# A change to a kernel

A Trainium2 kernel in raw Bass. Each change is traced through the code before it is run; then its result is given, and at the end why.

## The inputs

From the reference program:

~~~python
D_MODEL = 1024
BATCH = 1
SEQ = 1024
DEPTH = 1
HEAD_DIM = 64
ATTN_HEADS = 8
ATTN_KV_HEADS = 2
ATTN_GROUP = ATTN_HEADS // ATTN_KV_HEADS
RET_HEADS = 8
ATTN_WIDTH = ATTN_HEADS * HEAD_DIM
KV_WIDTH = ATTN_KV_HEADS * HEAD_DIM
RET_WIDTH = RET_HEADS * HEAD_DIM
MIX_WIDTH = ATTN_WIDTH + RET_WIDTH
IN_PROJ = ATTN_WIDTH + 2 * KV_WIDTH + 4 * RET_WIDTH
WINDOW = 128
BLOCK = 128
RET_CHUNK = 128
ROPE_THETA = 10000.0
D_FF = -(-8 * D_MODEL // (3 * 256)) * 256
EPS = 1e-6
NEG_INF = -1e30
DIL_GROUPS = ((128, 1), (512, 4), (2048, 16))
N_GROUPS = 3
HEADS_PER_GROUP = 4
N_ATTN_HEADS = N_GROUPS * HEADS_PER_GROUP
ATTN_W = N_ATTN_HEADS * HEAD_DIM
ATTN_OUT_W = HEADS_PER_GROUP * HEAD_DIM
BLK = 128
SGU_CHUNK = 128
SGU_GROUPS = 4
SGU_W = 512
SGU_GROUP_W = SGU_W // SGU_GROUPS
N_BRANCH = 2
IN_W = 3 * ATTN_W + 2 * SGU_W + N_BRANCH * D_MODEL
MEM_LEN = 256
MEM_HEADS = 4
MEM_HEAD_DIM = 128
MEM_W = MEM_HEADS * MEM_HEAD_DIM
D_FF_2 = -(-8 * D_MODEL // (3 * 256)) * 256
def setup_inputs(seed=0):
    out = dict(first_inputs(seed))
    for name, value in second_inputs(seed + 1).items():
        if name != "x":
            out[name + "_2"] = value
    return out
def setup_inputs(seed=0):
    import zlib
    import numpy as np
    out = dict(_drawn_inputs(seed))
    spreads = {}
    factors = {'q_norm_w': 8.0,
     'k_norm_w': 8.0,
     'attn_sink': 8.0,
     'ret_norm_w': 6.138,
     'ffn_norm_w': 3.774,
     'g_mix_2': 6.577,
     'b_gate_2': 4.126,
     'g_sgu_2': 8.0,
     'g_cross_2': 8.0,
     'g_mem_2': 8.0,
     'g_ffn_2': 13.162}
    for name, (base, spread) in spreads.items():
        noise = np.random.default_rng([zlib.crc32(name.encode()), seed]).standard_normal(out[name].shape)
        drawn = base * np.exp(spread * noise) if base else spread * noise
        out[name] = __import__('jax').numpy.asarray(drawn.astype(out[name].dtype))
    for name, factor in factors.items():
        out[name] = (out[name] * factor).astype(out[name].dtype)
    return out
~~~

## The kernel

This version passes the check below. Parts that the changes do not touch are left out, as marked.

~~~python
from contextlib import ExitStack
import numpy as np
import concourse.bass as bass
from concourse import mybir
F32 = mybir.dt.float32
F32R = mybir.dt.float32r
ACT = mybir.ActivationFunctionType
ALU = mybir.AluOpType
AX = mybir.AxisListType
P = 128
S = 1024
D = 1024
KT = D // P
# ... lines 14 to 20 left out
U_Q1, U_K1, U_V1, U_RK, U_RV, U_RQ, U_RG = 0, 4, 5, 6, 10, 14, 18
# ... lines 22 to 45 left out
def ffn_tables():
    done, slot, freed, piece = {}, {}, [], {}
    n = 0
    for kind, b in SEQ:
# ... lines 50 to 72 left out
DONE, SLOT, FREED, PIECE, N_DONE = ffn_tables()
# ... lines 74 to 78 left out
V_N1, V_F1, V_GMIX, V_GCROSS, V_GMEM, V_GFFN, V_GFIN = (8 * i for i in range(7))
V_BGATE = 56
V_QN, V_KN = 72, 73
# ... lines 82 to 128 left out
class Count:
    def __init__(self, sem, n=0):
        self.sem, self.n, self.reg, self.per = sem, n, None, 0
# ... lines 132 to 142 left out
    uses, seen = [], [0] * 6
# ... lines 144 to 154 left out
def program(nc, xT, memT, ws, vec, cst, rope, bias, wsp, bsg, outT):
    ctx = ExitStack()
    uses = stage_bank_uses()
    def sem(name):
        return ctx.enter_context(nc.semaphore(name))
    with ctx:
        def sb(stack, name, shape, dt=F32):
            return stack.enter_context(nc.sbuf_tensor(name, shape, dt))
        with ExitStack() as st:
            XH = sb(st, "XH", [P, KT, S], F32R)
            XL = sb(st, "XL", [P, KT, S], F32R)
        with ExitStack() as st:
            CST2 = sb(st, "CST2", [P, NCONST - C_DIF1])
            DT = sb(st, "DT", [P, 2, 4, P])
# ... lines 169 to 174 stand in the diff
            KZ = sb(st, "KZ", [P, 2, 8, 64])
            QX = sb(st, "QX", [P, 2, 2, 4, P])
            SI = sb(st, "SI", [P, 2, 2, 4, P])
        sb(ctx, "moving_place", [P, 2 * KT * S])
        WRAW = sb(ctx, "WRAW", [P, 2, 1024])
# ... lines 180 to 185 stand in the diff
        XX = sb(ctx, "XX", [P, 2048])
        STAT = sb(ctx, "STAT", [P, 96])
        with ExitStack() as st:
            RK = sb(st, "RK", [P, 4, S])
            RV = sb(st, "RV", [P, NB, 512])
            RQ = sb(st, "RQ", [P, 4, S])
            RG = sb(st, "RG", [P, 4, S])
# ... lines 193 to 195 left out
            ROPE = sb(st, "ROPE", [P, 2, S])
# ... lines 197 to 200 left out
        with ExitStack() as st:
            H = sb(st, "H", [P, KT, S])
# ... lines 203 to 244 left out
        PS = ctx.enter_context(nc.psum_tensor("PS", [P, 8, HALF], F32))
        SB, OB, MB = 4, 6, 7
        IDENT, BD, ONES = (CST[:, c:c + P] for c in (C_ID, C_BD, C_ONE))
        def v(col, n=1):
            return VEC[:, col:col + n]
        def half(h):
            return slice(h * HALF, (h + 1) * HALF)
# ... lines 252 to 254 left out
        vec_in, x_in, rope_in, mask_in, cst2_in, xr_in = map(sem, ("vec_in", "x_in", "rope_in", "mask_in", "cst2_in", "xr_in"))
        x_in2, bias_in0, bias_in1, sgu_in, mem_in = map(sem, ("x_in2", "bias_in0", "bias_in1", "sgu_in", "mem_in"))
        h_out, y_out = map(sem, ("h_out", "y_out"))
        x_part = [sem(f"x_part{q}") for q in range(4)]
        raw_in = [sem("raw_in0"), sem("raw_in1")]
        hi_split, unit_split = map(sem, ("hi_split", "unit_split"))
        full = [sem(f"bank{b}_full") for b in range(6)]
        free = [sem(f"bank{b}_free") for b in range(6)]
        scaled, x_high, x_split = map(sem, ("scaled", "x_high", "x_split"))
        squared, summed = map(sem, ("squared", "summed"))
        col_sum, root, inv_root, spread = map(sem, ("col_sum", "root", "inv_root", "spread"))
        m_full, m_free = map(sem, ("m_full", "m_free"))
        sq_ready, proj_done, rot_read = map(sem, ("sq_ready", "proj_done", "rot_read"))
        scores, masked, negmax, exped, probs = map(sem, ("scores", "masked", "negmax", "exped", "probs"))
        turned, pt_ready, pv_done, o_out = map(sem, ("turned", "pt_ready", "pv_done", "o_out"))
        act_step, dve_step = map(sem, ("act_step", "dve_step"))
        vec_ready = sem("vec_ready")
        r_tab_d, r_tab_a = map(sem, ("r_tab_d", "r_tab_a"))
# ... lines 273 to 279 stand in the diff
        p1_copied, u2_made, c11_made, v_made, c22_made, w_made, c21_made, c12_made = map(sem, (
            "p1_copied", "u2_made", "c11_made", "v_made", "c22_made", "w_made", "c21_made", "c12_made"))
        th_made, gate_mul, hid_made, hid_high, hid_low, h_added = map(sem, (
            "th_made", "gate_mul", "hid_made", "hid_high", "hid_low", "h_added"))
        diffs, rescaled = map(sem, ("diffs", "rescaled"))
        gelu_sq, gelu_arg, gelu_th, v_root, v_ready, w_masked = map(sem, (
            "gelu_sq", "gelu_arg", "gelu_th", "v_root", "v_ready", "w_masked"))
        ya_val, ya_high, ya_split, ys_val, ys_high, ys_split, mix_read, merged = map(sem, (
            "ya_val", "ya_high", "ya_split", "ys_val", "ys_high", "ys_split", "mix_read", "merged"))
        h_back = [sem(f"h_back{i}") for i in range(4)]
        mem_sq, mem_sum, mem_root, mem_inv, mem_spread, mem_val, mem_high, mem_split = map(sem, (
            "mem_sq", "mem_sum", "mem_root", "mem_inv", "mem_spread", "mem_val", "mem_high", "mem_split"))
        vm_turned, vm_copied, final = map(sem, ("vm_turned", "vm_copied", "final"))
        block = ctx.enter_context(nc.Block())
        XS_N1, XS_Y1, XS_F1, XS_GMIX, XS_MG, XS_CR, XS_YC, XS_F2 = 0, 16, 32, 48, 64, 80, 96, 104
        def slots(u0, u1):
            return ([(u0, 0), (u0 + 1, 0), (u0, 1), (u0 + 1, 1)]
                    + [(u, h) for u in range(u0 + 2, u1) for h in range(2)])
        SLOTS1 = slots(0, U_WO1)
        KIND1 = "qqqqkv" + "rrrr" + "vvvv" + "RRRR" + "gggg"
        def window(b):
            k0 = max(b - 1, 0)
# ... lines 302 to 307 stand in the diff
            return t[:, 4 * (q % 2):4 * (q % 2) + 4, half(q // 2)]
        def x_squares(q):
            return (XX[:] if q % 2 == 0 else ROOM[:]).rearrange("p (k t) -> p k t", k=4)
        def r_squares(n):
            return (ACC[:, 0], ACC[:, 1], SQ[:, 0], SQ[:, 1])[n % 4]
# ... lines 313 to 316 left out
        def unit_done(eng, u):
            eng.wait_ge(full[2 * (u % 2) + 1], u // 2 + 1)
# ... lines 319 to 404 left out
        def _(sp):
# ... lines 406 to 418 left out
            def ffn(f, u0):
                for r in range(N_PIECE):
                    kind, b, q = PIECE_OF[r]
                    if r < 4:
                        sp.wait_ge(unit_split, 2 * (u0 - 1 + r // 2))
# ... lines 424 to 447 left out
        def _(pool):
            def split_unit(i, j, wait_used):
                pool.wait_ge(raw_in[j], 16 * i + 16)
                if wait_used:
                    pool.wait_ge(full[2 * j + 1], i)
# ... lines 453 to 457 left out
            pool.wait_ge(vec_in, 32)
# ... lines 459 to 464 left out
            pool.wait_ge(proj_done, 26)
# ... lines 466 to 489 left out
            def fast(f, b):
# ... lines 491 to 497 left out
                pool.tensor_tensor(S1, a21, a22, ALU.add).then_inc(w_sum, 1)
# ... lines 499 to 514 left out
            def ffn(f, u0):
# ... lines 516 to 526 left out
                for n in range(8):
                    pool.wait_ge(squared, base + n + 1)
                    pool.wait_ge(summed, base + n)
                    pool.tensor_tensor(ACC[:, 0], ACC[:, 0], SQ[:, n % 2], ALU.add).then_inc(summed, 1)
# ... lines 531 to 545 left out
        def _(pe):
            nm = Count(m_full)
            def products(bank, j, kts, rh, rl, wcol=0, cols=HALF, hook=None, split=None):
# ... lines 549 to 558 left out
                last.then_inc(full[bank], 1)
            def unit_half(u, h, hook=None):
# ... lines 561 to 563 left out
                products(bank, j, range(KT), lambda kt: XH[:, kt, half(h)], lambda kt: XL[:, kt, half(h)], hook=hook,
                         split=None if h else 2 * u + 2)
            def first_units(u0, xs, k=None, between=None):
                for h in range(2):
                    for u in (u0, u0 + 1):
# ... lines 569 to 583 stand in the diff
                            if h == 0 and kt in (0, 4):
                                pe.wait_ge(unit_split, 2 * u + 1 + kt // 4)
                            pe.wait_ge(x_high, xs + 8 * h + kt + 1)
                            pe.matmul(PS[:, bank], WH[:, j, w], XH[:, kt, half(h)], start=(kt == 0), stop=False)
                            pe.matmul(PS[:, bank], WL[:, j, w], XH[:, kt, half(h)], start=False, stop=False)
                            pe.wait_ge(x_split, xs + 8 * h + kt + 1)
                            last = pe.matmul(PS[:, bank], WH[:, j, w], XL[:, kt, half(h)], start=False, stop=(kt == KT - 1))
                            if kt == KT - 1:
                                last.then_inc(full[bank], 1)
            def norm_sums(k, h):
                pe.wait_ge(summed, 2 * h + 2 if not k else 16 * k + 4 if h else 16 * k - 4 if k in (2, 5) else 16 * k + 3)
                for b in range(4 * h, 4 * h + 4):
                    last = pe.matmul(PS[:, MB, b:b + 1], ACC[:, b // 4, blk(b % 4)], ONES[:, 0:1], start=True, stop=True)
                last.then_inc(col_sum, 1)
            def norm_spread(k, h):
                pe.wait_ge(inv_root, 2 * k + h + 1)
                for b in range(4 * h, 4 * h + 4):
                    last = pe.matmul(PS[:, OB + h, blk(b % 4)], STAT[:, 8 + b:9 + b].to_broadcast((P, P)), IDENT,
                                     start=True, stop=True)
                last.then_inc(spread, 1)
            def last_unit(u, k, kts=range(KT), rh=None, rl=None):
                j = u % 2
                for h in range(2):
                    def hook(kt):
                        if h == 1 and kt == kts[len(kts) // 2]:
                            norm_sums(k, 0)
                    bank = 2 * j + h
                    pe.wait_ge(free[bank], uses[u][bank])
                    products(bank, j, kts, rh[h] if rh else (lambda kt: XH[:, kt, half(h)]),
                             rl[h] if rl else (lambda kt: XL[:, kt, half(h)]), hook=hook, split=None if h else 2 * u + 2)
# ... lines 614 to 622 stand in the diff
                if s == 0:
                    pe.wait_ge(proj_done, 10)
                if s == 1:
                    pe.wait_ge(masked, 1)
# ... lines 627 to 643 left out
            def values1(s):
# ... lines 645 to 650 left out
                for kt in range(nk):
                    for hh in range(2):
                        last = pe.matmul(PS[64 * hh:64 * hh + 64, OB, 0:P], V1[:, k0 + kt, 64 * hh:64 * hh + 64],
                                         PT1[:, kt, blk(hh)], start=(kt == 0), stop=(kt == nk - 1))
                last.then_inc(pv_done, 1)
            def after1(g):
                u, h = SLOTS1[g]
# ... lines 658 to 666 stand in the diff
                    pe.wait_ge(free[bank], uses[u][bank] + 1)
                    pe.wait_ge(m_free, nm.n)
                    for b in range(4):
# ... lines 670 to 676 stand in the diff
                s = g - 12
                if s >= 0:
                    scores1(s)
                def hook(kt):
# ... lines 681 to 687 stand in the diff
                if s >= 1:
                    values1(s - 1)
            turn1(31)
            values1(31)
            def r_turn(t):
                c = r_chunk(t)
                if t == 0:
# ... lines 695 to 698 left out
                    pe.wait_ge(proj_done, 26)
# ... lines 700 to 769 left out
            for c in range(NB):
# ... lines 771 to 775 left out
                r_outs(c)
                if c == 4:
                    r_sums(0)
# ... lines 779 to 788 stand in the diff
                first_units(u0, xs, between=between)
                with pe.Fori(1, 3) as i:
                    for j in range(2):
                        loop_unit(u0, i, j)
                for h in range(2):
                    unit_half(u0 + 6, h)
                last_unit(u0 + 7, k)
            def loop_unit(u0, i, j, kts=range(KT), rh=None, rl=None, hwait=None):
                for h in range(2):
                    bank = 2 * j + h
                    pe.wait_ge(free[bank], i + uses[u0][bank])
                    products(bank, j, kts, rh[h] if rh else (lambda kt: XH[:, kt, half(h)]),
                             rl[h] if rl else (lambda kt: XL[:, kt, half(h)]),
                             hook=hwait(h) if hwait else None,
                             split=None if h else 4 * i + 2 * (u0 + j + 1) if len(kts) > 4 else 4 * i + 2 * (u0 + j) + 1)
            def ffn(f, u0, xs, k):
# ... lines 805 to 810 left out
                def plain(b):
                    first = 4 * b
                    if b == 0:
                        for bank in range(4):
                            pe.wait_ge(free[bank], uses[u0][bank])
                    else:
                        pe.wait_ge(x_split, xs + 16)
                        pe.wait_ge(free[4], uses[u0][4])
                        pe.wait_ge(free[5], uses[u0][5])
                    for h in range(2):
                        for kt in range(KT):
# ... lines 822 to 824 left out
                            for m in range(2):
# ... lines 826 to 834 left out
                                if b == 0:
                                    pe.wait_ge(x_split, xs + 8 * h + kt + 1)
# ... lines 837 to 932 left out
            def through_mb(k, n):
# ... lines 934 to 948 left out
                if item[0] == "v":
                    u = U_G[item[1]] + 4 + item[2]
                    src = [ACC[:, item[3], blk(c)] for c in range(4)]
# ... lines 952 to 954 left out
                else:
# ... lines 956 to 958 left out
                    src = [ACC[:, h, blk(c)] for c in range(4)]
# ... lines 960 to 1097 left out
            def cross_out(n, second, h):
# ... lines 1099 to 1103 left out
                if n == 0:
                    pe.wait_ge(x_split, XS_YC + 4 * h + 4)
# ... lines 1106 to 1128 left out
        def _(act):
# ... lines 1130 to 1135 left out
            def norm_root(k, h):
                if h == 0:
                    load_sqrt()
                act.wait_ge(col_sum, 2 * k + h + 1)
                act.activation(STAT[:, 4 * h:4 * h + 4], PS[:, MB, 4 * h:4 * h + 4], ACT.Sqrt, scale=1.0 / D,
                               bias=v(V_EPS)).then_inc(root, 1)
            def high(dst, src, scale=1.0):
                act.activation(dst, src, ACT.Copy, scale=scale).then_inc(x_high, 1)
                nx.n += 1
            def norm_high(k, first=0, last=16):
                for n in range(first, last):
                    if n == 2 and k != 3:
                        norm_root(k, 1)
                    act.wait_ge(scaled, nsc.n + 1)
                    nsc.n += 1
                    high(XH[:, n % 8, half(n // 8)], XX[:, (n % 2) * HALF:(n % 2 + 1) * HALF])
            def square(t, h, bank, use):
                act.wait_ge(free[bank], use + 1)
                act.wait_ge(summed, nsq.n - 1)
                act.activation(SQ[:, nsq.n % 2], H[:, t, half(h)], ACT.Square).then_inc(squared, 1)
                nsq.n += 1
            def last_squares(u, k):
                for t in (6, 7):
                    for h in range(2):
                        bank = 2 * ((u + t) % 2) + h
                        square(t, h, bank, uses[u + t][bank])
                        if (t, h) == (7, 0):
                            norm_root(k, 0)
            act.dma_start(VEC[:], vec).then_inc(vec_in, 16)
            act.dma_start(CST[:], cst[:, 0:NKEEP]).then_inc(vec_in, 16)
# ... lines 1166 to 1219 stand in the diff
                if kind in "qk":
# ... lines 1221 to 1227 stand in the diff
                    nm.n += 1
                    src = PS[:, MB].rearrange("p (a b) -> p a b", a=4)
                    if u == U_V1:
                        dst = V1[:, 4 * h:4 * h + 4, :]
                    else:
                        dst = RV[:, 4 * h:4 * h + 4, blk(u - U_RV)]
                    act.activation(dst, src, ACT.Copy).then_inc(m_free, 1)
# ... lines 1235 to 1243 left out
            def copy_turned1(s):
                nk = window(s // 4)[1]
                act.wait_ge(turned, s + 1)
                if s >= 1:
                    act.wait_ge(pv_done, s)
# ... lines 1249 to 1264 stand in the diff
            act.wait_ge(x_split, 16)
            act.activation(GC[:, 0], v(V_LF, 4), ACT.Exp, scale=float(P))
            act.activation(GC[:, 1], v(V_LB, 4), ACT.Exp, scale=float(P))
            act.activation(ZT[:, 0], v(V_LFB, 8), ACT.Exp, scale=v(V_ZF))
            act.activation(ZT[:, 1], v(V_LBB, 8), ACT.Exp, scale=v(V_ZB)).then_inc(r_tab_a, 1)
            act.wait_ge(cst2_in, 16)
            for d in range(2):
                for j in range(4):
                    c = (C_XF, C_XB)[d] - C_DIF1
                    last = act.activation(XI[:, d, j], CST2[:, c:c + P], ACT.Exp, scale=v((V_LF, V_LB)[d] + j))
# ... lines 1275 to 1277 left out
            def r_copy(c):
                act.wait_ge(r_out, c + 1)
                act.activation(RQ[0:64, :, blk(c)], PS[0:64, OB].rearrange("p (a b) -> p a b", a=4), ACT.Copy)
                act.activation(RQ[64:128, :, blk(c)], PS[64:128, OB + 1].rearrange("p (a b) -> p a b", a=4),
                               ACT.Copy).then_inc(r_copied, 1)
            def r_square(h):
                if h:
                    act.wait_ge(r_sum, 1)
                else:
                    act.wait_ge(r_copied, 4)
                    act.wait_ge(m_full, nm.n)
# ... lines 1289 to 1292 left out
            def r_roots(h):
                act.wait_ge(r_sum, h + 1)
                act.activation(r_stat(h), PS[:, 3 + h, 0:32], ACT.Sqrt, scale=1.0 / 64, bias=v(V_EPS)).then_inc(r_root, 1)
# ... lines 1296 to 1302 left out
            for n in range(16):
                kt, h = n % 8, n // 8
                if n == 4:
                    r_square(1)
                    act.dma_start(H[:, 0:4], xT[:, 0:4]).then_inc(x_in, 16)
                    act.dma_start(H[:, 4:8], xT[:, 4:8]).then_inc(x_in2, 16)
# ... lines 1309 to 1313 left out
            def residual(u0, k):
                if k is None:
                    return
                with act.Fori(0, 3) as i:
                    nsq.loop(i, 4)
                    for j in range(2):
                        for h in range(2):
                            bank = 2 * j + h
                            act.wait_ge(free[bank], i + (uses[u0][bank] + 1))
                            act.wait_ge(summed, nsq.at(1))
                            act.activation(SQ[:, h], H[:, 2 * i + j, half(h)], ACT.Square).then_inc(squared, 1)
# ... lines 1325 to 1327 left out
            def vm_copy(n):
                act.wait_ge(vm_turned, n + 1)
                act.activation(VM[:, :, blk(n)], PS[:, 4, 0:2 * P].rearrange("p (a b) -> p a b", a=2),
                               ACT.Copy).then_inc(vm_copied, 1)
            def ffn(f, k):
                hid, bases = 44 * f, N_DONE * f
                def high_part(s):
# ... lines 1335 to 1343 left out
                    act.activation(WHS[:, s % 4], weight(s), ACT.Copy).then_inc(w_high, 1)
# ... lines 1345 to 1348 left out
                def tanh(b, h, src):
                    if b:
                        act.wait_ge(hid_low, hid + 2 * (b - 1) + h + 1)
                    act.activation(TH2[:, h], src, ACT.Tanh, scale=0.5).then_inc(th_made, 1)
                def hidden_high(b, h):
                    act.wait_ge(hid_made, hid + 2 * b + h + 1)
                    act.activation(HH[:, b % 2, half(h)], TH2[:, h], ACT.Copy).then_inc(hid_high, 1)
                def t_highs(kt):
                    base = 16 * f + 4 * kt
                    act.wait_ge(t_made, base + 1)
                    act.activation(XH[:, kt, half(1)], XX[:, 0:HALF], ACT.Copy).then_inc(t_high, 1)
                    act.wait_ge(t_made, base + 4)
                    for n, at in ((1, 2), (2, 0), (3, 4)):
                        act.activation(TR[:, kt, at], XX[:, HALF * n:HALF * (n + 1)], ACT.Copy).then_inc(t_high, 1)
# ... lines 1363 to 1388 left out
                for kind, b in SEQ[2:]:
                    if kind == "fast":
                        at, first = FAST * f + b - 2, 4 * (b % 2)
                        for name in GROUPS:
                            done = DONE[kind, b, name]
                            high_parts(done)
                            act.wait_ge(prod, bases + done)
                            if name == "P1":
                                act.wait_ge(gate_mul, hid + 2 * b - 1)
                                act.activation(P1C, PS[:, first], ACT.Copy).then_inc(p1_copied, 1)
# ... lines 1399 to 1409 left out
                    for o in range(16):
                        high_parts(DONE[kind, b, o])
                        if b == DOWNS - 1:
                            act.wait_ge(h_added, 16 * DOWNS * f + 16 * b + o + 1)
                            act.wait_ge(summed, nsq.n - 1)
                            t, h = down_tile(b, o)
                            act.activation(SQ[:, nsq.n % 2], H[:, t, half(h)], ACT.Square).then_inc(squared, 1)
# ... lines 1417 to 1434 left out
            def evacuate2(k):
# ... lines 1436 to 1440 left out
                if kind in "qkv":
# ... lines 1442 to 1449 left out
                    src = d.rearrange("p (j r) -> p j r", r=(1, 4, 16)[g])
                    act.activation(by_residue(dst, h, g), src, ACT.Copy,
                                   scale=0.125 if kind == "q" else 1.0).then_inc(free[bank], 1)
# ... lines 1453 to 1483 left out
            def copy_mb(k, n):
# ... lines 1485 to 1489 left out
                src = PS[:, MB].rearrange("p (a b) -> p a b", a=4)
# ... lines 1491 to 1497 left out
            for k in range(57):
                done = [k - 1] if k else []
# ... lines 1500 to 1544 left out
            for i in range(1, 8):
                for n in range(2):
                    u = U_GATE + 3 * i + n
                    for h in range(2):
                        bank = 2 * (u % 2) + h
                        act.wait_ge(full[bank], uses[u][bank] + 1)
# ... lines 1551 to 1554 left out
            for n in range(16):
# ... lines 1556 to 1559 left out
                if n == 7:
                    unit_done(act, U_GATE + 23)
                    for q in range(4):
                        act.dma_start(H[:, 2 * q:2 * q + 2], H_DRAM[:, 2 * q:2 * q + 2]).then_inc(h_back[q], 16)
                    act.dma_start(MT[:], memT).then_inc(mem_in, 16)
                high(XH[:, n % 8, half(n // 8)], mg(n % 8)[:, half(n // 8)], scale=0.5)
            def memory_key(n):
                u = MEM_UNITS[n]
                bank = 2 * (u % 2) + 1
                act.wait_ge(full[bank], uses[u][bank] + 1)
                act.activation(KM[:, n], PS[:, bank, 0:MEM], ACT.Copy).then_inc(free[bank], 1)
            act.wait_ge(mem_in, 16)
            act.activation(XX[:], MT[:].rearrange("p a b -> p (a b)"), ACT.Square).then_inc(mem_sq, 1)
            for t in range(8):
# ... lines 1574 to 1579 left out
                if t == 1:
                    act.wait_ge(mem_sum, 1)
                    act.activation(STAT[:, 40:42], PS[:, MB, 0:2], ACT.Sqrt, scale=1.0 / D, bias=v(V_EPS)).then_inc(mem_root, 1)
                if t == 3:
                    act.wait_ge(mem_val, 1)
                    act.activation(MH[:].rearrange("p a b -> p (a b)"), XX[:], ACT.Copy).then_inc(mem_high, 1)
# ... lines 1586 to 1588 left out
            for n in range(3, 8):
# ... lines 1590 to 1593 left out
                else:
                    act.wait_ge(full[bank], uses[u][bank] + 1)
                    if n == 4:
                        act.wait_ge(col_sum, 8)
                    if n >= 6:
                        act.wait_ge(vm_turned, n - 5)
                    act.activation(ACC[:, u % 2, 0:MEM], PS[:, bank, 0:MEM], ACT.Copy).then_inc(free[bank], 1)
# ... lines 1601 to 1605 left out
            for n in range(4):
                for h in range(2):
                    u = U_CQ + n
                    bank = 2 * (u % 2) + h
                    act.wait_ge(full[bank], uses[u][bank] + 1)
                    act.activation(CQ[:, n, half(h)], PS[:, bank], ACT.Copy, scale=128 ** -0.5).then_inc(free[bank], 1)
# ... lines 1612 to 1616 left out
            for c in range(18):
# ... lines 1618 to 1625 left out
                if c >= 2:
# ... lines 1627 to 1630 left out
                    act.activation(pt3(a), PS[:, 4 + a % 2].rearrange("p (a b) -> p a b", a=2),
                                   ACT.Copy).then_inc(pt_ready, 1)
# ... lines 1633 to 1645 left out
            for q in range(4):
                h, kts = q // 2, slice(4 * (q % 2), 4 * (q % 2) + 4)
                act.wait_ge(final, 4 * q + 4)
                act.dma_start(outT[:, kts, half(h)], H[:, kts, half(h)]).then_inc(y_out, 16)
            act.wait_ge(y_out, 64)
        @block.vector
        def _(dve):
# ... lines 1653 to 1660 left out
            def add_squares():
                h = nsm.n % 2
                dve.wait_ge(squared, nsm.at() + 1)
                dve.tensor_tensor(ACC[:, h], ACC[:, h], SQ[:, h], ALU.add).then_inc(summed, 1)
# ... lines 1665 to 1667 left out
            def low(dst, src, hi, scale=None):
                dve.wait_ge(x_high, nx.n + 1)
                nx.n += 1
                if scale is None:
                    ins = dve.tensor_tensor(dst, src, hi.bitcast(F32), ALU.subtract)
                else:
                    ins = dve.scalar_tensor_tensor(out=dst, in0=src, scalar=scale, in1=hi.bitcast(F32),
                                                   op0=ALU.mult, op1=ALU.subtract)
                ins.then_inc(x_split, 1)
            def norm_inverse(k, h):
                dve.wait_ge(root, 2 * k + h + 1)
                dve.reciprocal(STAT[:, 8 + 4 * h:12 + 4 * h], STAT[:, 4 * h:4 * h + 4]).then_inc(inv_root, 1)
            def norm_scale(k, gain):
                for n in range(17):
                    if n < 16:
                        kt, h = n % 8, n // 8
                        if n == 2:
                            norm_inverse(k, 1)
                        if kt == 0:
                            dve.wait_ge(spread, 2 * k + h + 1)
                        if nx.n:
                            dve.wait_ge(x_split, nx.n)
                        dve.scalar_tensor_tensor(out=XX[:, (n % 2) * HALF:(n % 2 + 1) * HALF], in0=H[:, kt, half(h)],
                                                 scalar=v(gain + kt), in1=PS[:, OB + h], op0=ALU.mult,
                                                 op1=ALU.mult).then_inc(scaled, 1)
                        nsc.n += 1
                    if n:
                        m = n - 1
                        if n == 16:
                            dve.wait_ge(scaled, nsc.n)
                        low(XL[:, m % 8, half(m // 8)], XX[:, (m % 2) * HALF:(m % 2 + 1) * HALF],
                            XH[:, m % 8, half(m // 8)])
            dve.wait_ge(vec_in, 32)
            lf = VEC[:, V_LF:V_LF + 8]
            lfb = VEC[:, V_LFB:V_LFB + 16]
            dve.scalar_tensor_tensor(out=lf, in0=lf, scalar=-1.0, in1=lf, op0=ALU.mult, op1=ALU.min)
# ... lines 1704 to 1725 stand in the diff
                kind = KIND1[u]
                a, r = ACC[:, g % 2], SQ[:, g % 2]
                if kind == "v":
# ... lines 1729 to 1739 stand in the diff
                    link(dve.tensor_tensor(a, a, r, ALU.add))
                    dve.wait_ge(m_free, g + 1)
                    link(dve.reciprocal(rt, rt))
                    dst = K1[:, half(h)] if kind == "k" else Q1[:, u, half(h)]
                    if kind == "q":
                        dve.scalar_tensor_tensor(out=dst, in0=a, scalar=0.125, in1=rt, op0=ALU.mult,
                                                 op1=ALU.mult).then_inc(proj_done, 1)
                    else:
                        dve.tensor_tensor(dst, a, rt, ALU.mult).then_inc(proj_done, 1)
                else:
                    dst = RK[:, u - U_RK, half(h)] if kind == "r" else RQ[:, u - U_RQ, half(h)]
                    dve.tensor_tensor(dst, a, r, ALU.add).then_inc(proj_done, 1)
            def stat(s, c, n=2):
                return STAT[:, 16 + 12 * (s % 2) + c:16 + 12 * (s % 2) + c + n]
            def soft1a(s):
# ... lines 1755 to 1765 left out
                dve.tensor_tensor(p, PS[:, SB:SB + 2, 0:nk], XX[:, off:off + nk].unsqueeze(1).broadcast_to((P, 2, nk)),
                                  ALU.add).then_inc(masked, 1)
# ... lines 1768 to 1773 left out
            def soft1b(s):
                nk = window(s // 4)[1] * P
                dve.wait_ge(exped, s + 1)
                link(dve.tensor_tensor(stat(s, 6), stat(s, 6), stat(s, 8), ALU.add))
# ... lines 1778 to 1780 left out
                    last = dve.tensor_scalar(p, p, stat(s, 10 + hh, 1), None, ALU.mult)
                last.then_inc(probs, 1)
            def attn_out1(s):
# ... lines 1784 to 1798 stand in the diff
                link(dve.tensor_scalar(DT[:, hh, j], CST2[:, 0:P], v(V_LFB + n), None, ALU.mult))
                ins = dve.scalar_tensor_tensor(out=DT[:, hh, j], in0=CST2[:, P:2 * P], scalar=v(V_LBB + n),
                                               in1=DT[:, hh, j], op0=ALU.mult, op1=ALU.add)
# ... lines 1802 to 1879 left out
            def add_result(t, h, bank, use):
                dve.wait_ge(full[bank], use + 1)
                x = H[:, t, half(h)]
                dve.tensor_tensor(x, x, PS[:, bank], ALU.add).then_inc(free[bank], 1)
            def residual(u0, k=None):
                sums = k is not None
                with dve.Fori(0, 3 if sums else 4) as i:
                    if sums:
                        nsm.loop(i, 4)
                    for j in range(2):
                        for h in range(2):
                            bank = 2 * j + h
                            dve.wait_ge(full[bank], i + (uses[u0][bank] + 1))
                            t = H[:, 2 * i + j, half(h)]
                            dve.tensor_tensor(t, t, PS[:, bank], ALU.add).then_inc(free[bank], 1)
                            if sums:
                                dve.wait_ge(squared, nsm.at() + 1)
                                dve.tensor_tensor(ACC[:, h], ACC[:, h], SQ[:, h], ALU.add).then_inc(summed, 1)
# ... lines 1898 to 1907 left out
            def ffn(f, k, gain):
                hid, bases = 44 * f, N_DONE * f
                for n in range(17):
                    if n < 16:
# ... lines 1912 to 1914 left out
                        if kt == 0:
                            dve.wait_ge(spread, 2 * k + h + 1)
                        dve.scalar_tensor_tensor(out=scaled_input(kt, h), in0=H[:, kt, half(h)], scalar=v(gain + kt),
                                                 in1=PS[:, OB + h], op0=ALU.mult, op1=ALU.mult).then_inc(scaled, 1)
# ... lines 1919 to 1925 left out
                def t_sums(kt):
# ... lines 1927 to 1938 left out
                    dve.tensor_tensor(XL[:, kt, half(1)], t1, XH[:, kt, half(1)].bitcast(F32), ALU.subtract).then_inc(t_split, 1)
# ... lines 1940 to 2314 left out
~~~

## The check

Each version is built for the chip and then run in the instruction-level simulator with its race detector on. The run must end, and the outputs must be finite and agree with the reference within bounds. A version can fail by a data race, a semaphore race, a deadlock, NaN or inf, wrong values, a read of memory that it has not written, or a refusal by the build. The simulator fills memory that was never written with NaN and refuses most reads of bytes that still belong to an earlier tile.

## Change 1, to the kernel above

~~~diff
--- before.py
+++ after.py
@@ -169,6 +169,7 @@
             XI = sb(st, "XI", [P, 2, 4, P])
             ZT = sb(st, "ZT", [P, 2, 8])
             GC = sb(st, "GC", [P, 2, 4])
+            sb(st, "to_64_bytes", [P, 8])
             BST = sb(st, "BST", [P, NB, 4, 64])
             FST = sb(st, "FST", [P, 2, 4, 64])
             TST = sb(st, "TST", [P, 4, 64])
@@ -180,6 +181,7 @@
         WH = sb(ctx, "WH", [P, 2, 1024], F32R)
         WL = sb(ctx, "WL", [P, 2, 1024], F32R)
         VEC = sb(ctx, "VEC", [P, NVEC])
+        sb(ctx, "as_the_weights", [P, 40])
         CST = sb(ctx, "CST", [P, NKEEP])
         ACC = sb(ctx, "ACC", [P, 2, HALF])
         SQ = sb(ctx, "SQ", [P, 2, HALF])
@@ -273,7 +275,7 @@
         r_turned, r_kz, r_kv, r_state, r_qx, r_in, r_si, r_out, r_copied = map(sem, (
             "r_turned", "r_kz", "r_kv", "r_state", "r_qx", "r_in", "r_si", "r_out", "r_copied"))
         r_sq, r_sum, r_root, r_inv, r_spread, r_norm = map(sem, ("r_sq", "r_sum", "r_root", "r_inv", "r_spread", "r_norm"))
-        gate_th = sem("gate_th")
+        gate_th, gated, turned_heads, rst_made = map(sem, ("gate_th", "gated", "turned_heads", "rst_made"))
         prod, w_sum, w_high, w_high0, w_low = map(sem, ("prod", "w_sum", "w_high", "w_high0", "w_low"))
         t_made, t_high, t_split = map(sem, ("t_made", "t_high", "t_split"))
         raw_ring = [sem(f"raw_ring{q}") for q in range(6)]
@@ -302,6 +304,11 @@
             return k0, min(b + 2, NB) - k0
         def prob(s):
             return XX[:, 768 * (s % 2):768 * (s % 2) + 768].rearrange("p (a b) -> p a b", a=2)
+        RST = [RG[:, 3, half(h)] for h in range(2)]
+        PD, MF = [], []
+        for g in range(44):
+            PD.append((PD[-1] if PD else 0) + (KIND1[SLOTS1[g][0]] in "qkrR"))
+            MF.append((MF[-1] if MF else 0) + (KIND1[SLOTS1[g][0]] in "qkv"))
         def r_chunk(t):
             return 7 - t if t < 7 else t - 7
         def x_piece(t, q):
@@ -569,15 +576,15 @@
                         bank = 2 * (u % 2) + h
                         if uses[u][bank]:
                             pe.wait_ge(free[bank], uses[u][bank])
-                    lag = 3 if h or k == 3 else 0
+                    lag = 3 if h or k == 3 or u0 == 0 else 0
                     for m in range(KT + lag):
                         for u, kt in ((u0, m), (u0 + 1, m - lag)):
                             if not 0 <= kt < KT:
                                 continue
                             if k is not None and h == 0 and u == u0 and kt == 3:
                                 norm_spread(k, 1)
-                            if between is not None and h == 0 and u == u0:
-                                between(kt)
+                            if between is not None and u == u0:
+                                between(h, kt)
                             j = u % 2
                             bank = 2 * j + h
                             w = blk(kt)
@@ -614,9 +621,6 @@
                 norm_spread(k, 0)
                 norm_sums(k, 1)
             pe.wait_ge(vec_in, 32)
-            norm_sums(0, 0)
-            norm_spread(0, 0)
-            norm_sums(0, 1)
             def scores1(s):
                 b, j = s // 4, s % 4
                 k0, nk = window(b)
@@ -658,9 +662,11 @@
                 bank = 2 * (u % 2) + h
                 kind = KIND1[u]
                 if kind in "qk":
-                    pe.wait_ge(free[bank], uses[u][bank] + 1)
+                    pe.wait_ge(turned_heads, PD[g])
                     if nm.n:
                         pe.wait_ge(m_free, nm.n)
+                    else:
+                        pe.wait_ge(rst_made, 2)
                     pe.matmul(PS[:, MB], BD, XX[:, (g % 2) * HALF:(g % 2 + 1) * HALF], start=True, stop=True).then_inc(m_full, 1)
                     nm.n += 1
                 elif kind == "v":
@@ -670,7 +676,13 @@
                         last = pe.transpose(PS[:, MB, blk(b)], ACC[:, g % 2, blk(b)], IDENT)
                     last.then_inc(m_full, 1)
                     nm.n += 1
-            first_units(0, XS_N1, 0)
+            def first_norm(h, kt):
+                if (h, kt) == (1, 0):
+                    norm_sums(0, 0)
+                if (h, kt) == (1, 3):
+                    norm_spread(0, 0)
+            first_units(0, XS_N1, between=first_norm)
+            norm_sums(0, 1)
             done = 0
             for g in range(4, 44):
                 u, h = SLOTS1[g]
@@ -681,7 +693,9 @@
                     nonlocal done
                     if kt == 4 and s >= 1:
                         turn1(s - 1)
-                    if done < g and (kt == 6 if g > 12 else kt == 7 or kt in (2, 5) and done < g - 1):
+                    if (g, kt) == (4, 2):
+                        norm_spread(0, 1)
+                    elif done < g - 1 and (kt == 6 if g > 12 else kt in (2, 5)):
                         after1(done)
                         done += 1
                 unit_half(u, h, hook=hook)
@@ -779,10 +793,10 @@
                 if c >= 5:
                     r_spreads(c - 5)
             r_spreads(3)
-            def second_half(kt):
-                if kt == 2:
+            def second_half(h, kt):
+                if (h, kt) == (0, 2):
                     r_sums(1)
-                if kt == 6:
+                if (h, kt) == (0, 6):
                     for n in range(4, 8):
                         r_spreads(n)
             def residual(u0, xs, k, between):
@@ -1166,54 +1180,56 @@
             for q in range(4):
                 act.dma_start(x_piece(H, q), x_piece(xT, q)).then_inc(x_part[q], 16)
             act.dma_start(ROPE[:], rope).then_inc(rope_in, 16)
-            for q in range(4):
+            def x_highs(q):
                 act.wait_ge(x_part[q], 16)
+                for i in range(4):
+                    kt, h = 4 * (q % 2) + i, half(q // 2)
+                    high(XH[:, kt, h], H[:, kt, h], v(V_N1 + kt))
+            def x_square(q):
                 if q >= 2:
                     act.wait_ge(summed, q - 1)
                 act.activation(x_squares(q), x_piece(H, q), ACT.Square).then_inc(squared, 1)
-                if q == 2:
-                    act.wait_ge(vec_in, 32)
-                    norm_root(0, 0)
+            def rst_copy(h):
+                act.wait_ge(spread, h + 1)
+                act.activation(RST[h], PS[:, OB + h], ACT.Copy).then_inc(rst_made, 1)
+            act.wait_ge(vec_in, 32)
+            x_highs(0)
+            x_highs(1)
+            x_square(0)
+            x_square(1)
+            x_highs(2)
+            x_highs(3)
+            x_square(2)
+            norm_root(0, 0)
+            x_square(3)
             nsq.n = 4
-            norm_high(0)
-            act.wait_ge(x_split, 16)
+            rst_copy(0)
+            act.wait_ge(summed, 4)
             act.dma_start(XX[:, 1536:1920], cst[:, C_MASK:C_MASK + 3 * P]).then_inc(mask_in, 16)
-            pd = []
-            for g in range(44):
-                kind = KIND1[SLOTS1[g][0]]
-                pd.append((pd[-1] if pd else 0) + (kind in "qkrR"))
-            mf = []
-            for g in range(44):
-                kind = KIND1[SLOTS1[g][0]]
-                mf.append((mf[-1] if mf else 0) + (kind in "qkv"))
             def evacuate1(g):
                 u, h = SLOTS1[g]
                 p = g % 2
                 bank = 2 * (u % 2) + h
                 kind = KIND1[u]
-                d = PS[:, bank]
-                act.wait_ge(full[bank], uses[u][bank] + 1)
-                if g >= 2 and pd[g - 2]:
-                    act.wait_ge(proj_done, pd[g - 2])
-                if g >= 2 and KIND1[(g - 2) // 2] == "v":
-                    act.wait_ge(m_full, mf[g - 2])
+                d = ACC[:, p]
                 if kind == "v":
-                    act.activation(ACC[:, p], d, ACT.Copy).then_inc(free[bank], 1)
-                elif kind == "g":
-                    if KIND1[(g - 2) // 2] == "g":
-                        ob = 2 * (((g - 2) // 2) % 2) + h
-                        act.wait_ge(free[ob], uses[(g - 2) // 2][ob] + 1)
-                    act.activation(ACC[:, p], d, ACT.Tanh, scale=0.5).then_inc(gate_th, 1)
+                    return
+                act.wait_ge(free[bank], uses[u][bank] + 1)
+                if g >= 2 and PD[g - 2]:
+                    act.wait_ge(proj_done, PD[g - 2])
+                if kind == "g":
+                    if g - 2 >= 2 * U_RG:
+                        act.wait_ge(gated, g - 2 - 2 * U_RG + 1)
+                    act.activation(SQ[:, p], d, ACT.Tanh, scale=0.5).then_inc(gate_th, 1)
                 else:
-                    scale = {"q": v(V_QN), "k": v(V_KN), "r": 0.125, "R": 1.0}[kind]
-                    act.activation(ACC[:, p], d, ACT.Copy, scale=scale)
+                    scale = {"r": 0.125, "R": 1.0}.get(kind)
                     for r in range(4):
                         src = slice(32 * (r ^ 1), 32 * (r ^ 1) + 32)
                         sc = scale if kind in "rR" else VEC[src, V_QN + (kind == "k"):V_QN + (kind == "k") + 1]
-                        last = act.activation(SQ[32 * r:32 * r + 32, p], PS[src, bank], ACT.Copy, scale=sc)
+                        last = act.activation(SQ[32 * r:32 * r + 32, p], ACC[src, p], ACT.Copy, scale=sc)
                     if kind in "qk":
                         last = act.activation(XX[:, p * HALF:(p + 1) * HALF], d, ACT.Square)
-                    last.then_inc(free[bank], 1)
+                    last.then_inc(turned_heads, 1)
             def after1(g):
                 u, h = SLOTS1[g]
                 kind = KIND1[u]
@@ -1221,7 +1237,7 @@
                     act.wait_ge(m_full, nm.n + 1)
                     nm.n += 1
                     if g:
-                        act.wait_ge(proj_done, pd[g - 1])
+                        act.wait_ge(proj_done, PD[g - 1])
                     act.activation(XX[:, 1024:1536], PS[:, MB], ACT.Sqrt, scale=1.0 / 64, bias=v(V_EPS)).then_inc(m_free, 1)
                 elif kind == "v":
                     act.wait_ge(m_full, nm.n + 1)
@@ -1249,16 +1265,19 @@
                 flat = PS[:, SB:SB + 2, :].rearrange("p a b -> p (a b)")
                 act.activation(PT1[:].rearrange("p a b -> p (a b)")[:, 0:nk * 2 * P], flat[:, 0:nk * 2 * P],
                                ACT.Copy).then_inc(pt_ready, 1)
-            for g in range(45):
-                if g:
+            for g in range(46):
+                if 1 <= g < 45:
                     evacuate1(g - 1)
+                if g == 2:
+                    norm_root(0, 1)
+                    rst_copy(1)
                 s = g - 12
                 if 0 <= s < 32:
                     exps1(s)
-                if s >= 1:
+                if 1 <= s < 33:
                     copy_turned1(s - 1)
-                if g:
-                    after1(g - 1)
+                if g >= 2:
+                    after1(g - 2)
             unit_done(act, U_WO1 - 1)
             act.dma_start(CST2[:], cst[:, C_DIF1:NCONST]).then_inc(cst2_in, 16)
             act.wait_ge(vec_ready, 1)
@@ -1704,22 +1723,45 @@
             dve.scalar_tensor_tensor(out=lfb, in0=lfb, scalar=-1.0, in1=lfb, op0=ALU.mult, op1=ALU.min)
             dve.tensor_scalar(v(V_SINK, 8), v(V_SINK, 8), -1.0, None, ALU.mult)
             dve.tensor_scalar(v(V_BGATE, 16), v(V_BGATE, 16), 0.5, None, ALU.mult).then_inc(vec_ready, 1)
-            for q in range(4):
+            def x_lows(q):
+                for i in range(4):
+                    kt, h = 4 * (q % 2) + i, half(q // 2)
+                    low(XL[:, kt, h], H[:, kt, h], XH[:, kt, h], v(V_N1 + kt))
+            def x_sums(q):
                 dve.wait_ge(squared, q + 1)
                 sq, acc = x_squares(q), ACC[:, q // 2]
                 link(dve.tensor_tensor(sq[:, 0:2], sq[:, 0:2], sq[:, 2:4], ALU.add))
                 a = sq[:, 0]
                 if q % 2:
+                    dve.wait_ge(summed, q)
                     link(dve.tensor_tensor(acc, acc, a, ALU.add))
                     a = acc
                 dve.tensor_tensor(acc, a, sq[:, 1], ALU.add).then_inc(summed, 1)
-                if q % 2 == 0:
-                    dve.wait_ge(summed, q + 1)
-                if q == 2:
-                    norm_inverse(0, 0)
+            x_lows(0)
+            x_lows(1)
+            x_sums(0)
+            x_sums(1)
+            x_lows(2)
+            x_lows(3)
+            x_sums(2)
+            norm_inverse(0, 0)
+            x_sums(3)
             nsm.n = 4
-            norm_scale(0, V_N1)
             dve.wait_ge(rope_in, 16)
+            def rooted1(g):
+                u, h = SLOTS1[g]
+                bank = 2 * (u % 2) + h
+                dve.wait_ge(full[bank], uses[u][bank] + 1)
+                dve.wait_ge(rst_made, h + 1)
+                if g < 2:
+                    dve.wait_ge(col_sum, g + 1)
+                elif KIND1[SLOTS1[g - 2][0]] == "v":
+                    dve.wait_ge(m_full, MF[g - 2])
+                elif KIND1[SLOTS1[g - 2][0]] == "g":
+                    dve.wait_ge(gated, g - 2 - 2 * U_RG + 1)
+                else:
+                    dve.wait_ge(proj_done, PD[g - 2])
+                dve.tensor_tensor(ACC[:, g % 2], PS[:, bank], RST[h], ALU.mult).then_inc(free[bank], 1)
             def finish1(g):
                 u, h = SLOTS1[g]
                 bank = 2 * (u % 2) + h
@@ -1729,11 +1771,16 @@
                     return
                 if kind == "g":
                     dve.wait_ge(gate_th, g - 2 * U_RG + 1)
-                    dve.scalar_tensor_tensor(out=RG[:, u - U_RG, half(h)], in0=a, scalar=1.0, in1=PS[:, bank],
-                                             op0=ALU.add, op1=ALU.mult).then_inc(free[bank], 1)
+                    dve.scalar_tensor_tensor(out=RG[:, u - U_RG, half(h)], in0=r, scalar=1.0, in1=a,
+                                             op0=ALU.add, op1=ALU.mult).then_inc(gated, 1)
                     return
-                dve.wait_ge(free[bank], uses[u][bank] + 1)
-                dve.tensor_tensor(a, a, ROPE[:, 0, half(h)], ALU.mult)
+                dve.wait_ge(turned_heads, PD[g])
+                if kind == "R":
+                    dve.tensor_tensor(a, a, ROPE[:, 0, half(h)], ALU.mult)
+                else:
+                    scale = {"q": v(V_QN), "k": v(V_KN), "r": 0.125}[kind]
+                    dve.scalar_tensor_tensor(out=a, in0=a, scalar=scale, in1=ROPE[:, 0, half(h)], op0=ALU.mult,
+                                             op1=ALU.mult)
                 link(dve.tensor_tensor(r, r, ROPE[:, 1, half(h)], ALU.mult))
                 if kind in "qk":
                     rt = XX[:, 1024:1536]
@@ -1784,15 +1831,19 @@
                 b, j = s // 4, s % 4
                 dve.wait_ge(pv_done, s + 1)
                 dve.tensor_copy(Q1[:, j, blk(b)], PS[:, OB, 0:P]).then_inc(o_out, 1)
-            for g in range(45):
+            for g in range(46):
                 s = g - 12
+                if g == 2:
+                    norm_inverse(0, 1)
+                if 1 <= g < 45:
+                    rooted1(g - 1)
                 if 0 <= s < 32:
                     soft1a(s)
-                if g:
-                    finish1(g - 1)
+                if g >= 2:
+                    finish1(g - 2)
                 if 0 <= s < 32:
                     soft1b(s)
-                if s >= 1:
+                if 1 <= s < 33:
                     attn_out1(s - 1)
             def r_decay(n):
                 j, hh = n // 2, n % 2
~~~

### Trace

1. The hunks, in order.
   - `to_64_bytes` (32 bytes per partition) and `as_the_weights` (160 bytes) are padding.
   - New semaphores `gated`, `turned_heads`, `rst_made`.
   - `RST` names `RG[:, 3, half(h)]`; `PD` and `MF` are running counts over the 44 slots.
   - PE `first_units`: lag 3 for u0 == 0, and `between(h, kt)`.
   - PE: the three early norm calls are removed. `norm_sums(0, 0)` moves to (1, 0), `norm_spread(0, 0)` to (1, 3), `norm_sums(0, 1)` after `first_units`, and `norm_spread(0, 1)` to the hook of slot 4 at kt 2.
   - PE `after1` waits on `turned_heads` and `rst_made`; `second_half` takes h.
   - ACT: `x_highs`, `x_square` and `rst_copy` replace `norm_high(0)`; `evacuate1` reads `ACC` rather than PSUM; its loop has 46 trips with the second root at g == 2.
   - DVE: `x_lows`, `x_sums` and the new `rooted1`, which evacuates PSUM times `RST` into `ACC`; `finish1` lags by two; its loop has 46 trips with the second inverse at g == 2.

2. The opening on DVE and ACT. ACT waits `vec_in` 32, then issues 8 highs, two squares, 8 highs, `x_square(2)`, `norm_root(0, 0)`, `x_square(3)`. DVE issues 8 lows, `x_sums(0)`, `x_sums(1)`, 8 lows, `x_sums(2)`, `norm_inverse(0, 0)`, `x_sums(3)`. Can `x_square(2)` overwrite XX while `x_sums(0)` reads it? It waits `summed` >= 1, which is `x_sums(0)`'s last instruction. `x_square(3)` waits 2, covering ROOM likewise. `low(..., v(V_N1 + kt))` recomputes H times gain minus XH, consistent with the high part. This place closes.

3. The first norm half. PE at (h, kt) = (1, 0) waits `summed` >= 2, which `x_sums(1)` gives; the h = 0 products need only `x_split` up to 8, from `x_lows(0)` and `x_lows(1)`. So `col_sum` becomes 1. ACT's `norm_root(0, 0)` waits `col_sum` 1, giving `root` = 1. DVE's `norm_inverse(0, 0)` waits `root` 1, giving `inv_root` = 1. PE at (1, 3) waits `inv_root` 1 and writes bank OB, giving `spread` = 1. Is there a cycle here? PE at (1, 0) needs `x_high` 9, issued by `x_highs(2)`, which precedes `norm_root(0, 0)` on ACT. No cycle. `rst_copy(0)` waits `spread` 1 and raises `rst_made` to 1.

4. The MB bank. `norm_sums(0, 1)` writes columns 4 to 7 of the bank from which `norm_root(0, 0)` reads columns 0 to 3. Could the write collide with that read? The Trainium skill's PSUM page says that two engines on one bank and quadrant collide even at disjoint columns. PE passed `inv_root` >= 1 at (1, 3), and that follows the finished root, so the ACT read is over before `norm_sums(0, 1)` issues. Closed by `pe.wait_ge(inv_root, 2 * k + h + 1)`.

5. `rooted1(0)`, DVE trip g = 1. SLOTS1[0] = (0, 0), bank 0. It waits `full[0]` 1, `rst_made` 1, `col_sum` 1, and overwrites `ACC[:, 0]`, whose sums PE has read by then. It raises `free[0]`. ACT trip g = 1 runs `evacuate1(0)`: it waits `free[0]` >= 1, which is met, turns the heads from ACC into SQ, and squares into `XX[:, 0:512]`. ACT waited `summed` 4 before the loop, so the square sums no longer need XX. This trip completes on both engines.

6. Trip g = 2 on ACT. The printed order is:
   `if 1 <= g < 45: evacuate1(g - 1)`, then `if g == 2: norm_root(0, 1)` and `rst_copy(1)`.
   `evacuate1(1)` has SLOTS1[1] = (1, 0), bank 2·1 + 0 = 2, kind q. Its first wait is `act.wait_ge(free[bank], uses[u][bank] + 1)`, at least 1. Only after this whole call does ACT reach the second root.

7. Trip g = 2 on DVE. The printed order is:
   `if g == 2: norm_inverse(0, 1)`, then `rooted1(g - 1)`.
   `norm_inverse(0, 1)` waits `root` >= 2·0 + 1 + 1 = 2. `rooted1(1)`, which raises `free[2]` to 1, comes behind that wait on the same in-order queue.

8. Can either wait be met by another line? For `root`: the printed increments are in `norm_root` alone. `norm_root(0, 0)` gave 1; the old call that gave 2 sat in `norm_high(0)` at `n == 2`, and the diff removes `norm_high(0)`. The remaining source is `norm_root(0, 1)`, behind `evacuate1(1)`. For `free[2]`: the old increment was in `evacuate1` itself; now the increment for this slot is the one in `rooted1`, on DVE. The other printed increments of `free` belong to later phases of the same ACT and DVE streams, so they stand behind the same two waits. PE increments `full`, not `free`, and the Pool engine cannot touch PSUM, so it has no evacuation to report.

9. The cycle with numbers: ACT holds at `free[2]` >= 1 with `free[2]` = 0. DVE holds at `root` >= 2 with `root` = 1. ACT's release needs DVE past `norm_inverse(0, 1)`; DVE's release needs ACT past `evacuate1(1)`. Might PE break it? PE runs through `first_units`, does `norm_sums(0, 1)` (`col_sum` = 2), then in slot 4 at kt 2 reaches `norm_spread(0, 1)`, which waits `inv_root` 2 and stops too. The Trainium skill says that ScalarE and VectorE queues are strict FIFO, so neither engine can move its later instruction ahead of its blocked one. Nothing in the timing of DMAs changes this.

10. The remaining places, briefly. `RST` lies in RG's last tile: `finish1(42)` overwrites half 0 after `rooted1(42)` read it, and `finish1(43)` writes half 1 behind `gate_th`, which follows `evacuate1(43)` and so `free` from `rooted1(43)`. That aliasing closes. `rooted1` takes one PSUM and one SBUF tensor input, which is legal for VectorE. What ROOM shares its bytes with is in left-out lines. `second_half` tests h explicitly, so the extra calls at h = 1 do nothing. The padding adds 192 bytes per partition, a small growth.

11. Weighing. Every earlier access traced is ordered by a wait, and the operands checked are legal. The circular wait at g = 2 is met on every schedule, in the first projection slots, before any output exists. The forecast is a hang: ACT at `free[2]`, DVE at `root`, PE at `inv_root`.

Verdict before the run: it deadlocks (chance of passing: 3 in 100).

### Result

The version deadlocked.

~~~text
DeadlockException: Deadlock detected!
simulate(): machine quiescent with 49 timeline(s) still parked — deadlock:
  core 0 I-16937: parked on SemWait { wait: SyncWait { sync_type: semaphore, id: 129, ant_name: Some("bank2_free"), wait_mode: sem_ge_imm, wait_value: Some(1), wait_reg: None }, receive_overhead_ns: 8 }
  core 0 I-20860: parked on SemWait { wait: SyncWait { sync_type: semaphore, id: 139, ant_name: Some("root"), wait_mode: sem_ge_imm, wait_value: Some(2), wait_reg: None }, receive_overhead_ns: 7 }
[cut]
~~~

## Trying a fix

Steps 6 to 9 already found this fault. I-16937, parked on `bank2_free` at 1, is ACT in `evacuate1(1)`; I-20860, parked on `root` at 2, is DVE in `norm_inverse(0, 1)`. Running `rooted1(1)` first on DVE supplies `free[2]`, and its own waits need no second root.

~~~diff
--- before.py
+++ after.py
@@ -1834,8 +1834,8 @@
             for g in range(46):
                 s = g - 12
+                if 1 <= g < 45:
+                    rooted1(g - 1)
                 if g == 2:
                     norm_inverse(0, 1)
-                if 1 <= g < 45:
-                    rooted1(g - 1)
                 if 0 <= s < 32:
                     soft1a(s)
~~~

`rooted1(1)` needs `full[2]` 1, `rst_made` 1 and `col_sum` 2, all reachable. ACT then finishes `evacuate1(1)` and the second root, DVE inverts it, and PE spreads it in slot 4. `ACC[:, 1]` is overwritten only after `col_sum` 2, so the sums stay safe. No count or size changes. The risk left is a race that the hang hid, likely around ROOM, whose placement is left out, or in the later attention slots. Chance of passing: 80 in 100.

The patched version passed the check.

The pass confirms that the two waits no longer block each other and that no second fault shows in the simulator; the patched version was not run on a chip. The patch cures the fault and adds no wait. It gives up issuing the inverse before slot 1's evacuation. By the printed waits, `norm_root(0, 1)` ahead of `evacuate1(g - 1)` on ACT would break the circle too. The forecast's ROOM remark rested on left-out lines.

## Why change 1 failed

Between two in-order queues, a wait must not stand ahead of an increment that the other queue needs before it can reach the increment which meets that wait. The code's waits give this, with the Trainium skill's PSUM page, which makes ScalarE and VectorE queues strict FIFO. By it a chip would hang too (not run). Before the change `evacuate1` read PSUM and, for slot 1, raised `free` itself, and `norm_high(0)` issued the second root before the slot loop.

The trace in hindsight. The verdict before the run was right. Steps 6 to 9 decided it: the orders of trip g == 2 on the two engines, with `free[2]` at 0 and `root` at 1, match both parked waits in the message.

Step 9's "waits `inv_root` 2 and stops too" follows from the code; the printed part of the message does not show that wait.

Step 10 left ROOM's sharing open, as it "is in left-out lines". The patched version keeps those lines, so its pass settles that doubt for the simulator only. Step 8 rested partly on printed increments, and the parked `root` wait confirms that no other line supplied the second one.

One figure is off, without bearing on the verdict: step 10's 192 bytes count `to_64_bytes`, which is allocated in a stack that closes before `moving_place` is allocated, so of the two pads only the 160 bytes of `as_the_weights` are added for the whole kernel.

To carry over. When a change moves a wait or an increment, such as a bank's release, to another place or engine, list for each loop trip the order of waits and increments on the in-order queues involved. A wait may stand ahead of an increment that another engine needs, as long as the wait can be met without that increment; follow each wait to its source and check that the path does not lead back.
